# A change to a kernel

A Trainium2 kernel in raw Bass. Each change is traced through the code before it is run; then its result is given, and at the end why.

## The inputs

From the reference program:

~~~python
D_MODEL = 1024
BATCH = 1
SEQ = 1024
DEPTH = 1
HEAD_DIM = 64
ATTN_WIDTH = 3 * D_MODEL // 4
N_ATTN_HEADS = ATTN_WIDTH // HEAD_DIM
CONV_WIDTH = D_MODEL - ATTN_WIDTH
MIX_WIDTH = ATTN_WIDTH + CONV_WIDTH
IN_WIDTH = 4 * ATTN_WIDTH + 4 * CONV_WIDTH
CONV_K = 3
DILATED_PATTERNS = ((128, 1), (512, 4), (2048, 16))
BLOCK = 128
ROPE_THETA = 10000.0
NORM_EPS = 1e-6
N_MEM = 256
EPS = 1e-6
MLSTM_HEADS = 4
MLSTM_HEAD_DIM = D_MODEL // MLSTM_HEADS
MLSTM_DIM = MLSTM_HEADS * MLSTM_HEAD_DIM
MLSTM_CHUNK = 128
CONV_WIDTH_2 = 4
SGU_GROUPS = 8
SGU_GROUP_DIM = D_MODEL // SGU_GROUPS
SGU_DIM = SGU_GROUPS * SGU_GROUP_DIM
SGU_CHUNK = 128
N_BRANCH = 2
IN_WIDTHS = (2 * MLSTM_DIM, MLSTM_DIM, MLSTM_DIM, MLSTM_HEADS, MLSTM_HEADS, SGU_DIM, SGU_DIM, N_BRANCH * D_MODEL)
IN_DIM = sum(IN_WIDTHS)
SPLIT_POINTS = tuple(int(s) for s in np.cumsum(IN_WIDTHS)[:-1])
XATTN_HEADS = 4
XATTN_HEAD_DIM = D_MODEL // XATTN_HEADS
XATTN_DIM = XATTN_HEADS * XATTN_HEAD_DIM
def setup_inputs(seed=0):
    out = dict(first_inputs(seed))
    for name, value in second_inputs(seed + 1).items():
        if name != "x":
            out[name + "_2"] = value
    return out
def setup_inputs(seed=0):
    import zlib
    import numpy as np
    out = dict(_drawn_inputs(seed))
    spreads = {}
    factors = {'norm_post_g': 4.059,
     'norm_mix_g_2': 3.753,
     'b_gate_2': 8.0,
     'conv_b_2': 49.031,
     'mh_norm_g_2': 6.629,
     'sgu_norm_g_2': 8.0,
     'b_s_2': 5.117,
     'norm_x_g_2': 8.0,
     'norm_mem_g_2': 8.0,
     'norm_moe_g_2': 3.042,
     'b_rg_2': 34.19,
     'b_re_2': 19.67,
     'norm_f_g_2': 7.917}
    for name, (base, spread) in spreads.items():
        noise = np.random.default_rng([zlib.crc32(name.encode()), seed]).standard_normal(out[name].shape)
        drawn = base * np.exp(spread * noise) if base else spread * noise
        out[name] = __import__('jax').numpy.asarray(drawn.astype(out[name].dtype))
    for name, factor in factors.items():
        out[name] = (out[name] * factor).astype(out[name].dtype)
    return out
~~~

## The kernel

This version passes the check below. Parts that the changes do not touch are left out, as marked.

~~~python
import math
from contextlib import ExitStack
import numpy as np
import concourse.bass as bass
from concourse import mybir
F32 = mybir.dt.float32
F32R = mybir.dt.float32r
I32 = mybir.dt.int32
U32 = mybir.dt.uint32
ALU = mybir.AluOpType
ACT = mybir.ActivationFunctionType
AX = mybir.AxisListType.X
P = 128
D = 1024
S = 1024
KC = D // P
NT = S // P
BANK = 512
# ... lines 19 to 21 left out
AW = 768
NH = AW // HD
CW = 256
SCALE = HD ** -0.5
MH, MD, MV = 4, 256, 257
NMEM = 256
# ... lines 28 to 61 left out
    return np.ascontiguousarray(np.concatenate([c[n] for n in CONST_COLS], axis=1).astype(np.float32))
class Tally:
    def __init__(self, nc, ctx, name):
        self.sem, self.n = ctx.enter_context(nc.semaphore(name)), 0
    def inc(self, ins, by=1):
# ... lines 67 to 69 left out
class Core:
    def __init__(self, nc, io, ctx):
        self.nc, self.io, self.ctx, self.in_use = nc, io, ctx, []
# ... lines 73 to 77 left out
    def sem(self, name):
        self.in_use.append(self.nc.alloc_semaphore(name=name))
        return self.in_use[-1]
    def retire_semaphores(self, keep=()):
# ... lines 82 to 96 left out
    def __init__(self, nc, stack, name, shape, side=None):
        self.hi = stack.enter_context(nc.sbuf_tensor(f"{name}_hi", shape, F32R, side=side))
        self.lo = stack.enter_context(nc.sbuf_tensor(f"{name}_lo", shape, F32R, side=side))
HEADS_OF_CHUNK = {"vo": 2, "g": 4}
class Weights:
    def __init__(self, c, stack, tag, sources, groups, R=12, pre=KC, first=None, side=None):
        nc, tag = c.nc, f"{tag}_w"
        self.c, self.tag, self.sources, self.groups, self.R, self.pre = c, tag, sources, groups, R, pre
# ... lines 105 to 111 left out
        self.done, self.freed = c.sem(f"{tag}_done"), c.sem(f"{tag}_freed")
# ... lines 113 to 117 left out
        self.first = {i: min((g for g, x in enumerate(groups) if x[0] == i), default=0) for i in range(len(sources))}
# ... lines 119 to 121 left out
        for i in range(len(sources)):
            kinds = [x[1] for x in groups if x[0] == i]
            if kinds and kinds[0] in HEADS_OF_CHUNK:
                for k in range(KC):
                    head = k // HEADS_OF_CHUNK[kinds[0]]
                    self.by_heads[KC * i + k] = max(g for g, x in enumerate(groups) if x[0] == i and x[2] == head)
            self.counted.append(self.counted[-1] + (0 if KC * i in self.by_heads else KC - 1))
    def extend(self, stack, side=None):
# ... lines 130 to 145 left out
    def load(self, sp, q0=0, q1=None):
# ... lines 147 to 174 left out
    def prepare(self, pool, n0=0, n1=None):
        for n in range(n0, self.pre if n1 is None else n1):
            self.round_hi(pool, self.c.nc.gpsimd.tensor_copy, n)
            self.take_lo(pool, self.c.nc.gpsimd.tensor_tensor, n)
# ... lines 179 to 186 left out
    def before(self, act, g):
        if g >= len(self.groups):
            return
        copy = lambda out, in_: self.c.nc.scalar.activation(out, in_, ACT.Copy)
# ... lines 191 to 196 left out
        i, kind = self.groups[g][0:2]
# ... lines 198 to 211 left out
def by_rows(w, a, b):
    return w.rearrange("(p k) n -> p k n", k=KC)[:, :, a:b]
def by_chunks(w, a, b):
    return w.rearrange("(k p) n -> p k n", p=P)[:, :, a:b]
# ... lines 216 to 220 left out
class Banks:
    N = 4
# ... lines 223 to 231 left out
        i, kind, a, w, t = weights.groups[g]
# ... lines 233 to 241 left out
def matmul_groups(pe, weights, hT, ps, n_banks, span=None, begun=0):
# ... lines 243 to 245 left out
    for g in span or range(len(weights.groups)):
        i, kind, a, w, t = weights.groups[g]
# ... lines 248 to 268 left out
        ins.then_inc(weights.done, 1)
        yield g
def first_weights(c, stack):
    w = c.io["w_in"]
    qk_cols, v_at, g_at, c_at = 2 * AW, 2 * AW, 3 * AW, 4 * AW
# ... lines 274 to 287 stand in the diff
        sources.append(([by_rows(w, i * BANK, (i + 1) * BANK)], BANK))
    at["v"] = len(groups)
    for a, wd in ((0, BANK), (BANK, AW - BANK)):
        groups += [(len(sources), "rows", 0, wd, t) for t in range(NT)]
        sources.append(([by_rows(w, v_at + a, v_at + a + wd)], wd))
# ... lines 293 to 306 left out
    weights = Weights(c, stack, "p1", sources, groups, R=11, pre=0)
    weights.at = at
    return weights
class HeadBuffers:
    def __init__(self, c, stack):
        nc = c.nc
        with nc.sbuf_tensor("conv_z", [P, 4, S], F32) as self.conv_z:
            pass
        first = stack.enter_context(nc.sbuf_tensor("att_qk_first", [P, 2, S], F32))
        self.logc = stack.enter_context(nc.sbuf_tensor("logc", [P, S], F32))[:, :]
        self.scales = stack.enter_context(nc.sbuf_tensor("att_scales", [P, 2, BANK], F32))
        self.v_rows = stack.enter_context(nc.sbuf_tensor("att_v", [P, 2, 2 * BANK], F32))
# ... lines 319 to 324 left out
    def load_qk(self, engine, hp, q_dram, k_dram):
        b = hp % 2
        engine.dma_start(self.qk[b][:, 0, :], q_dram[hp]).then_inc(self.qk_in[b], 16)
        engine.dma_start(self.qk[b][:, 1, :], k_dram[hp]).then_inc(self.qk_in[b], 16)
# ... lines 329 to 331 left out
def memory_products(pe, weights, kT, vT, ps, n_banks, span):
    for g in span:
        i, kind, a, w, t = weights.groups[g]
# ... lines 335 to 355 left out
        ins.then_inc(weights.done, 1)
        yield g
def project_first(c, weights, hT, q_dram, k_dram, v_dram, mixT, heads, vo_dram, g_dram):
    nc, io = c.nc, c.io
    groups, at = weights.groups, weights.at
    n_vo, n_0 = at["vo"], at["q"]
    n_qk, n_v, n_c = at["v"], at["conv"], at["gate"]
# ... lines 363 to 369 stand in the diff
    n_xs, n_x, n_sq, n_gain = mixT[:, 0:2, :], mixT[:, 2:2 + SLOTS, :], mixT[:, 6, :], mixT[:, 7, :]
    m_x = n_x[:, SLOTS - TM:SLOTS, :]
    with ExitStack() as s:
# ... lines 373 to 376 left out
        rms_ready, scaled, turned = c.sem("n1_rms"), c.sem("n1_scaled"), c.sem("n1_turned")
        rounded, rest, eps_ready = c.sem("n1_rounded"), c.sem("n1_rest"), c.sem("n1_eps")
        m_ss = s.enter_context(nc.sbuf_tensor("nm_ss", [P, 3, TM], F32))
# ... lines 380 to 386 stand in the diff
        cw = s.enter_context(nc.sbuf_tensor("conv_taps", [P, 3, CW // P], F32))
        cz, v_sb = heads.conv_z, heads.v_rows
        cu = s.enter_context(nc.sbuf_tensor("conv_u", [P, S + 2], F32))
        ps = s.enter_context(nc.psum_tensor("p1_ps", [P, NB, BANK], F32))
        pt = s.enter_context(nc.psum_tensor("p1_pt", [P, 2, BANK], F32))
        qk_sb = s.enter_context(nc.sbuf_tensor("p1_qk", [P, 2, BANK // P, P], F32))
        tables_in = c.sem("rope_tables_in")
        done, freed = weights.done, weights.freed
# ... lines 395 to 400 left out
        m_junk = qk_sb[:, :, :, :].rearrange("p a j n -> p (a j n)")
# ... lines 402 to 408 stand in the diff
                def load_rows(t):
# ... lines 410 to 417 stand in the diff
                sp.dma_start(n_gain, io["norm_pre_g"].partition_broadcast(P)).then_inc(g_in, 16)
                weights.load(sp, 2, 4)
                sp.dma_start(c.small[:, P:], io["consts"][:, P:CONST_AT["cos"]]).then_inc(c.const_rest, 16)
                for t in range(TM):
                    sp.wait_ge(m_scaled, t + 1)
                    load_rows(SLOTS - TM + t)
                weights.load(sp, 4, 2 * (n_src + 1))
# ... lines 425 to 427 left out
                weights.load(sp, 2 * (n_src + 1))
                sp.wait_ge(c.const_rest, 16)
# ... lines 430 to 437 stand in the diff
                heads.load_v(sp, 0, v_dram)
            @block.gpsimd
            def _(pool):
                a = CONST_AT["cos"]
                pool.dma_start(cs[:, :], io["consts"][:, a:a + 2 * NT * 32]).then_inc(tables_in, 16)
                for j in range(CW // P):
                    with nc.allow_non_contiguous_dma(reason="a few hundred taps, once"):
# ... lines 445 to 460 stand in the diff
            def _(pe):
                def turn(g):
# ... lines 463 to 465 left out
                    for j in range(BANK // P):
                        ins = pe.transpose(pt[:, g % 2, j * P:(j + 1) * P], rot[:, g % 2, j * P:(j + 1) * P],
                                           c.const("ident"))
                    ins.then_inc(rot_turned, 1)
                def turn_rows(t):
# ... lines 471 to 475 left out
                    ins.then_inc(turned, 1)
# ... lines 477 to 482 left out
                pe.wait_ge(m_rest, TM)
# ... lines 484 to 498 left out
            def _(dve):
# ... lines 500 to 513 left out
                def rotate(g):
# ... lines 515 to 527 left out
                    dve.wait_ge(freed, n_0 + g + 1)
# ... lines 529 to 538 left out
                dve.wait_ge(m_gain_in, 16)
                for t in range(TM):
                    dve.wait_ge(m_in[t], 16)
# ... lines 542 to 549 left out
                for g in range(n_0):
# ... lines 551 to 556 left out
                    if g < n_vo:
                        half, j = (kT, g) if g < KC else (vT, g - KC)
# ... lines 559 to 569 stand in the diff
                        take_low_rows(t - 1)
                    if t == 2:
# ... lines 572 to 575 left out
                for g in range(NT - 2, n_qk - n_0):
# ... lines 577 to 590 left out
            def _(act):
                def keep(g):
                    i, t = g // NT, g % NT
                    act.wait_ge(rot_turned, g + 1)
                    if g >= 2:
                        act.wait_ge(qk_out[g % 2], 32 * (g // 2))
                    nc.scalar.activation(qk_sb[:, g % 2, :, :], pt[:, g % 2, :].rearrange("p (j n) -> p j n", j=4),
                                         ACT.Copy).then_inc(rot_kept, 1)
                    act.wait_ge(rot_kept, g + 1)
                    for a in range(2):
                        chunk = 4 * i + 2 * a
                        dst = q_dram if chunk < AW // P else k_dram
                        act.dma_start(dst[chunk % (AW // P):chunk % (AW // P) + 2, :, t * P:(t + 1) * P
                                          ].rearrange("j p n -> p j n"),
                                      qk_sb[:, g % 2, 2 * a:2 * a + 2, :]).then_inc(qk_out[g % 2], 16)
# ... lines 606 to 610 left out
                                         bias=eps[:, :]).then_inc(rms_ready, 1)
                def take_high_rows(t):
# ... lines 613 to 618 stand in the diff
                    act.wait_ge(m_in[t], 16)
                    c.astep(act, nc.scalar.activation(m_junk, m_x[:, t, :], ACT.Square, accum_out=m_ss[:, 0, t:t + 1]))
                    nc.scalar.activation(m_ss[:, 1, t:t + 1], m_ss[:, 0, t:t + 1], ACT.Sqrt, scale=1.0 / D,
                                         bias=eps[:, :]).then_inc(m_rms, 1)
                for t in range(TM):
                    act.wait_ge(m_turned, t + 1)
                    nc.scalar.activation(mnT.hi[:, :, t * P:(t + 1) * P], m_pt[t].rearrange("p (k n) -> p k n", k=KC),
                                         ACT.Copy).then_inc(m_rounded, 1)
                for g in range(n_0):
# ... lines 628 to 631 left out
                        take_high_rows(0 if g == 10 else 1)
                    if g < n_vo:
# ... lines 634 to 645 stand in the diff
                        take_high_rows(t - 1)
                    if t == 4:
                        weights.before(act, n_0)
                    if t >= 3:
                        keep(t - 3)
                take_high_rows(NT - 1)
# ... lines 652 to 659 stand in the diff
                    if g > n_qk:
                        weights.before(act, g)
                    act.wait_ge(done, g + 1)
                    if g < n_v:
# ... lines 664 to 666 left out
                        nc.scalar.activation(v_sb[:, m % 2, 0:wd], ps[:, g % NB, 0:wd], ACT.Copy).then_inc(freed, 1)
# ... lines 668 to 678 left out
                    if g < n_v:
                        act.wait_ge(freed, g + 1)
                        act.dma_start(v_rows[t, :, a:a + wd], v_sb[:, m % 2, 0:wd]).then_inc(v_out[m % 2], 16)
                    else:
                        ins.then_inc(freed, 1)
def attention(c, heads, q_dram, k_dram, v_dram, mixT, next_weights):
    nc, io = c.nc, c.io
    HALF, PAIRS = NT // 2, NH // 2
# ... lines 687 to 713 left out
    with ExitStack() as s:
# ... lines 715 to 727 left out
        turned, kept = c.sem("att_turned"), [c.sem(f"att_kept{k}") for k in range(2)]
# ... lines 729 to 742 left out
        with nc.Block() as block:
# ... lines 744 to 830 left out
            def _(dve):
# ... lines 832 to 844 left out
                def keep(n):
                    at = first_column(n)
                    dve.wait_ge(turned, 2 * n + 1)
                    if n >= RING:
                        dve.wait_ge(summed, n - RING + 1)
                    nc.vector.tensor_copy(pT[:, n % RING, 0, at:], ps_t[:, 0, at:]).then_inc(kept[0], 1)
# ... lines 851 to 876 left out
            def _(act):
# ... lines 878 to 883 left out
                def keep(n):
                    at = first_column(n)
                    act.wait_ge(turned, 2 * n + 2)
                    if n >= RING:
                        act.wait_ge(summed, n - RING + 1)
                    nc.scalar.activation(pT[:, n % RING, 1, at:], ps_t[:, 1, at:], ACT.Copy).then_inc(kept[1], 1)
# ... lines 890 to 909 left out
    sources = [([by_chunks(w, n * BANK, (n + 1) * BANK)], BANK) for n in range(2)]
    return Weights(c, stack, tag, sources, [], R=2 * KC, pre=2 * KC, side="right")
# ... lines 912 to 915 left out
        self.m_hi = stack.enter_context(nc.sbuf_tensor(f"{tag}_m_hi", [P, 2, KC, P], F32R, side="right"))
        self.ps = ps
        self.done, self.rounded, self.rest = c.sem(f"{tag}_done"), c.sem(f"{tag}_rounded"), c.sem(f"{tag}_rest")
# ... lines 919 to 930 left out
def project_out(c, tag, weights, plain, cols, src, dst, gain, hT_lo=None, post_gain=None, next_weights=None,
# ... lines 932 to 934 left out
    with ExitStack() as s:
        m_hi = begun.m_hi if begun else s.enter_context(nc.sbuf_tensor(f"{tag}_m_hi", [P, 2, KC, P], F32R, side="right"))
        x = begun.x if begun else s.enter_context(nc.sbuf_tensor(f"{tag}_x", [P, 2, D], F32, side="right"))
        xs = s.enter_context(nc.sbuf_tensor(f"{tag}_xs", [P, D], F32, side="right"))
        junk = s.enter_context(nc.sbuf_tensor(f"{tag}_junk", [P, D], F32, side="right"))
        g = s.enter_context(nc.sbuf_tensor(f"{tag}_g", [P, D], F32, side="right"))
        if post_gain is not None:
            pg = s.enter_context(nc.sbuf_tensor(f"{tag}_pg", [P, D], F32, side="right"))
        ss = s.enter_context(nc.sbuf_tensor(f"{tag}_ss", [P, 6, NT], F32, side="right"))
        eps = s.enter_context(nc.sbuf_tensor(f"{tag}_eps", [P, 1], F32, side="right"))
# ... lines 945 to 950 left out
        pt = s.enter_context(nc.psum_tensor(f"{tag}_pt", [P, D], F32))
# ... lines 952 to 954 left out
        if begun:
            done, rounded, rest, first_hi, first_lo = begun.done, begun.rounded, begun.rest, begun.first_hi, begun.first_lo
        else:
            done, rounded, rest = c.sem(f"{tag}_done"), c.sem(f"{tag}_rounded"), c.sem(f"{tag}_rest")
            first_hi, first_lo = c.sem(f"{tag}_first_hi"), c.sem(f"{tag}_first_lo")
        rms_ready, scaled, turned = c.sem(f"{tag}_rms"), c.sem(f"{tag}_scaled"), c.sem(f"{tag}_turned")
# ... lines 961 to 1105 left out
    sources = [([by_rows(w, at + n * BANK, at + (n + 1) * BANK)], BANK) for n in range(D // BANK)]
    groups = [(panel0 + n, "rows", 0, BANK, t) for n in range(D // BANK) for t in range(NT)]
# ... lines 1108 to 1110 left out
    sources, groups = [], []
    for at in (SV_AT, U_AT, GB_AT):
        a, b = row_panels(w, at, len(sources))
        sources, groups = sources + a, groups + b
# ... lines 1115 to 1129 left out
def spatial_gate(c, weights, hT, ps, yb_dram, y_out):
    nc, io = c.nc, c.io
    groups = weights.groups
    span, halves, chunks = weights.part(*SGU_PANELS)
    per = len(span) // 3
    NB = 4
    yb_t = yb_dram.rearrange("(t p) d -> t p d", p=P)
    with ExitStack() as s:
        sv = s.enter_context(nc.sbuf_tensor("sgu_v", [P, NT, D], F32))
        gb = s.enter_context(nc.sbuf_tensor("sgu_gate", [P, NB, BANK], F32))
# ... lines 1140 to 1147 left out
        done, freed = weights.done, weights.freed
# ... lines 1149 to 1244 left out
def output_gate(c, weights, hT, ps, og_dram, y_out, out):
    nc, io = c.nc, c.io
    groups = weights.groups
    span, halves, chunks = weights.part(*GATE_PANELS)
    NB = 4
# ... lines 1250 to 1255 left out
        done, freed = weights.done, weights.freed
# ... lines 1257 to 1314 left out
class FirstChunk:
    def __init__(self, c, stack):
        self.qk = stack.enter_context(c.nc.sbuf_tensor("ml_qk_first", [P, 2 * KC, P], F32, side="right"))
        self.v = stack.enter_context(c.nc.sbuf_tensor("ml_v_first", [P, MH, MV], F32, side="right"))
        stack.enter_context(c.nc.sbuf_tensor("ml_v_rest", [P, ALIGN - MH * MV % ALIGN - 4], F32, side="right"))
# ... lines 1320 to 1336 left out
    def keep(self, engine):
        for n in range(2):
            engine.dma_start(self.dram[:, n, :, :].rearrange("t h n -> h t n"),
                             self.rows(n).rearrange("h (t n) -> h t n", t=NT)).then_inc(self.kept, 16)
# ... lines 1341 to 1347 left out
def project_qkv(c, weights, hT, ps, qk_dram, v_dram, wide_rows, chunks, cols, decay, og_out):
    nc, io = c.nc, c.io
    w = io["w_in_2"]
    groups = weights.groups
    span, halves, chunks_ = weights.part(*QKV_PANELS)
    NB, NSUB, TAPS = 4, 2 * D // P, 4
# ... lines 1354 to 1357 left out
    with ExitStack() as s:
        rows = s.enter_context(nc.sbuf_tensor("ml_rows", [MH, 4, S], F32))
        m = s.enter_context(nc.sbuf_tensor("ml_m", [MH, NT + 1], F32))
        dec = s.enter_context(nc.sbuf_tensor("ml_decay", [MH, NT], F32))
        v_sb = s.enter_context(nc.sbuf_tensor("qkv_v", [P, 2, BANK], F32))
# ... lines 1363 to 1374 left out
        done, freed, if_done = weights.done, weights.freed, c.sem("if_done")
# ... lines 1376 to 1378 left out
        diffs, row_weights, turned = c.sem("ml_diffs"), c.sem("ml_weights"), c.sem("ml_turned")
# ... lines 1380 to 1558 left out
def mlstm(c, qk_dram, v_dram, v_out, wide_rows, chunks, cols, decay, og_dram, yb_dram, mT, next_weights, out, out_cols):
    nc, io = c.nc, c.io
    og_t, yb_t = og_dram.rearrange("(t p) d -> t p d", p=P), yb_dram.rearrange("(t p) d -> t p d", p=P)
    R = MD ** -0.5
    with ExitStack() as s:
# ... lines 1564 to 1599 left out
        with nc.Block() as block:
# ... lines 1601 to 1721 left out
            def _(dve):
# ... lines 1723 to 1747 left out
                def head(t, h):
                    u = MH * t + h
                    dve.wait_ge(n_done, u + 1)
                    n = p_n[:, u % 2, :]
                    if u >= 1:
                        dve.wait_ge(h_ready, u)
                    c.vstep(dve, nc.vector.tensor_scalar(den[:, 0:1], n[:, MD:MV], -1.0, cols[:, t, C_FLOOR, h:h + 1],
                                                         ALU.mult, ALU.max))
                    c.vstep(dve, nc.vector.tensor_tensor(den[:, 0:1], n[:, MD:MV], den[:, 0:1], ALU.max))
                    c.vstep(dve, nc.vector.reciprocal(den[:, 1:2], den[:, 0:1]))
                    if t >= 2 and h == 0:
                        dve.wait_ge(m_turned, t - 1)
                    nc.vector.tensor_scalar(hh[:, t % 2, h * MD:(h + 1) * MD], n[:, 0:MD], den[:, 1:2], None, ALU.mult
                                            ).then_inc(h_ready, 1)
                    if t == NT - 1:
                        return
                    dve.wait_ge(c_done, u + 1)
                    sh = st[:, h, :, :]
                    nc.vector.scalar_tensor_tensor(sh, sh, decay[:, h, t:t + 1], p_c[:, :, 0:MV], ALU.mult, ALU.add
                                                   ).then_inc(c_ready, 1)
# ... lines 1768 to 1815 left out
            def _(act):
# ... lines 1817 to 1832 left out
                def keep_mixed(t):
                    act.wait_ge(m_turned, t + 1)
                    nc.scalar.activation(mT[:, :, t * P:(t + 1) * P], p_t[:, :].rearrange("p (k n) -> p k n", k=KC),
                                         ACT.Copy).then_inc(m_kept, 1)
                def out_high(t, signal):
                    act.wait_ge(m_kept, t + 1)
                    act.wait_ge(c_done, MH * (NT - 2))
                    nc.scalar.activation(out.m_hi[:, t, :, :], mT[:, :, t * P:(t + 1) * P], ACT.Copy).then_inc(signal, 1)
# ... lines 1841 to 1866 left out
def memory_weights(c, stack, g_dram):
    sources = [([g_dram[pair]], BANK) for pair in range(2)]
    groups = [(pair, "rows", 0, BANK, t) for pair in range(2) for t in range(NT)]
    return Weights(c, stack, "p3", sources, groups, pre=4, first=4)
# ... lines 1871 to 1878 stand in the diff
    def multiply(self, pe, cols):
# ... lines 1880 to 1884 left out
def memory_attention(c, weights, hT, ps, pT, cols, begun):
    nc, groups, out_w = c.nc, weights.groups, begun.weights
# ... lines 1887 to 1893 stand in the diff
        done, freed = weights.done, weights.freed
        def tile(buffer, t):
            return buffer[:, :, t * P:(t + 1) * P]
        def head(h):
            return slice(h * NMEM, (h + 1) * NMEM)
        with nc.Block() as block:
            @block.sync
            def _(sp):
                weights.load(sp, 2)
                for q in range(2):
                    sp.wait_ge(weights.lo_done, 4 * (q + 3))
                    out_w.load(sp, q, q + 1)
                out_w.load(sp, 2)
            @block.gpsimd
            def _(pool):
                weights.take_los(pool, (KC, weights.n_chunks))
                for t in range(NT):
# ... lines 1911 to 1917 stand in the diff
                    pe.wait_ge(normed, i + 1)
# ... lines 1919 to 1925 stand in the diff
                    if g >= 2:
                        turn(g - 2)
                turn(N - 2)
                begun.multiply(pe, cols)
                turn(N - 1)
            @block.vector
            def _(dve):
                def normalize(i):
# ... lines 1934 to 1940 stand in the diff
                for g in range(N):
                    dve.wait_ge(done, g + 1)
                    c.vstep(dve, nc.vector.tensor_reduce(mx[:, 0, g, :], ps(g).rearrange("p (h m) -> p h m", h=2), AX,
                                                         ALU.max))
                    nc.vector.tensor_scalar(mx[:, 1, g, :], mx[:, 0, g, :], -R, None, ALU.mult).then_inc(maxed, 1)
                    if g >= 1:
                        normalize(g - 1)
                    if g == N - 2:
# ... lines 1949 to 1953 left out
            def _(act):
                def keep(i):
                    act.wait_ge(turned, i + 1)
                    panel, t = divmod(i, NT)
                    out = tile(pT, t)[:, MP:KC, :] if panel else tile(first, t)
                    nc.scalar.activation(out, pt[:, i % 2, :].rearrange("p (b n) -> p b n", b=MP), ACT.Copy
                                         ).then_inc(kept, 1)
                def round_hi(t):
                    act.wait_ge(moved, t + 1)
                    act.wait_ge(kept, NT + t + 1)
                    nc.scalar.activation(begun.m_hi[:, t, :, :], tile(pT, t), ACT.Copy
                                         ).then_inc(begun.rounded if t else begun.first_hi, 1)
# ... lines 1966 to 1983 stand in the diff
    with c.nc.allow_non_contiguous_dma(reason="36 columns, once"):
        sp.dma_start(wr[:, :, 0:NG], by_rows(io["w_rg_2"], 0, NG)).then_inc(w_in, 16)
        sp.dma_start(wr[:, :, NG:], by_rows(io["w_re_2"], 0, NE)).then_inc(w_in, 16)
    sp.dma_start(bias[:, 0:NG], io["b_rg_2"].partition_broadcast(P)).then_inc(w_in, 16)
    sp.dma_start(bias[:, NG:], io["b_re_2"].partition_broadcast(P)).then_inc(w_in, 16)
# ... lines 1989 to 1991 left out
            return s.enter_context(nc.sbuf_tensor(f"rt_{name}", [P] + shape, dt, side="right"))[:]
# ... lines 1993 to 2013 left out
        self.none, self.row = self.all[:, spare:spare + NE], self.all[:, spare + NE:spare + 2 * NE]
# ... lines 2015 to 2023 left out
def routed_rows(c, begun, plain, cols, src, dst, keep, gain, wr, g_cols, bias, pl, tb, expert_weights, gates,
# ... lines 2025 to 2029 left out
    weights, m_hi, rounded = begun.weights, begun.m_hi, begun.rounded
    iota32 = c.const("iota32").rearrange("p (t e) -> p t e", t=NT)
    with ExitStack() as s:
# ... lines 2033 to 2038 left out
        ps = begun.ps, s.enter_context(nc.psum_tensor("o3_ps_second", [P, 2, BANK], F32))
        pt = s.enter_context(nc.psum_tensor("o3_pt", [P, D], F32))
# ... lines 2041 to 2048 left out
    router_ready, filled, cleared, chosen, ranked, placed, tabled, slots, pre, expd = (c.sem(f"rt_{n}") for n in (
# ... lines 2050 to 2086 left out
        expert_weights.load(sp, 1, down=False)
        sp.wait_ge(first_rows, 16)
        expert_weights.load(sp, 0, up=False)
        expert_weights.load(sp, 1, up=False)
# ... lines 2091 to 2100 left out
        nc.gpsimd.tensor_copy(earlier, c.const("before")).then_inc(filled, 1)
# ... lines 2102 to 2112 left out
    def rows_pe(pe):
# ... lines 2114 to 2142 left out
        for t in range(NT):
# ... lines 2144 to 2154 left out
            multiply(t, 1, KC // 2, KC).then_inc(done, 1)
# ... lines 2156 to 2174 left out
    def rows_act(act):
        def round_hi(t):
            if t >= 2:
                act.wait_ge(done, t - 1)
            nc.scalar.activation(m_hi[:, t % 2, :, :], tile(plain, t), ACT.Copy).then_inc(rounded, 1)
        def take_columns(t):
            act.wait_ge(turned, t + 1)
            nc.scalar.activation(tile(plain, t), pt[:, :].rearrange("p (k n) -> p k n", k=KC), ACT.Copy
                                 ).then_inc(columns, 1)
        def root_of_mean(t):
            act.wait_ge(y_ready, t + 1)
# ... lines 2186 to 2192 stand in the diff
            if t >= 1:
                take_columns(t - 1)
            act.wait_ge(done, t + 1)
# ... lines 2196 to 2199 left out
    def gates_act(act):
        act.wait_ge(pre, 1)
        nc.scalar.activation(tb.e4, tb.e4, ACT.Exp).then_inc(expd, 1)
        act.wait_ge(pre, 2)
        nc.scalar.activation(tb.v2, tb.v2, ACT.Exp).then_inc(expd, 1)
# ... lines 2205 to 2208 left out
    def rows_dve(dve):
# ... lines 2210 to 2226 left out
        def select(t0, t1):
# ... lines 2228 to 2244 left out
                ins.then_inc(chosen, 1)
            for k in range(2):
# ... lines 2247 to 2253 stand in the diff
            V.tensor_copy(tb.tokrow[:, k, :, 0], c.const("tokid"))
            V.tensor_scalar(tb.tokrow[:, k, :, 1], c.const("tokid"), float(S * k), None, ALU.add)
# ... lines 2256 to 2258 left out
        for t in range(NT):
            dve.wait_ge(done, t + 1)
            dve.wait_ge(x_in[t % 2], 16 * (t // 2 + 1))
            V.tensor_tensor(x[:, t % 2, :], rows(t), x[:, t % 2, :], ALU.add).then_inc(y_ready, 1)
            if t == NT - 1:
                logits(t - 1)
                for half in range(2):
                    dve.wait_ge(*((turned, NT) if half else (turned_half, 1)))
# ... lines 2267 to 2376 left out
    def allocate(self, stack, j, up=False, down=False):
# ... lines 2378 to 2386 left out
    def load(self, sp, b, up_lo=None, down_lo=None, up=True, down=True):
# ... lines 2388 to 2403 left out
def experts(c, weights, xn, y_rows, slot_token, slot_row, n_rest, xg, x3, tail, gates, out, routing):
    nc = c.nc
    KF, HALF, RING, NB = FF // P, KC // 2 * FF, 4, NE + 1
# ... lines 2407 to 2732 left out
    nc, io = c.nc, c.io
# ... lines 2734 to 2807 left out
class Halves:
    def __init__(self, hi, lo):
# ... lines 2810 to 2816 stand in the diff
    def scratch(name, rows):
        return nc.dram_tensor(name, (rows, D), F32, kind="Internal").ap()
    x1, x2, x3, xn = (scratch(f"{n}_rows", S) for n in ("x1", "x2", "x3", "xn"))
    og, yb, y_rows = scratch("og_rows", S), scratch("yb_rows", S), scratch("y_rows", 2 * S)
    q1, k1, v1 = (nc.dram_tensor(n, shape, F32, kind="Internal").ap()
                  for n, shape in (("q1_columns", (AW // P, P, S)), ("k1_columns", (AW // P, P, S)),
                                   ("v1_rows", (S, AW))))
    qk2, v2 = (nc.dram_tensor(n, shape, F32, kind="Internal").ap()
# ... lines 2825 to 2831 stand in the diff
            return ctx.enter_context(nc.sbuf_tensor(name, shape, dt))
# ... lines 2833 to 2835 left out
        with ExitStack() as late:
            with ExitStack() as front:
                front.enter_context(nc.sbuf_tensor("right_rest", [P, ALIGN - 8], F32, side="right"))
# ... lines 2839 to 2843 left out
                with ExitStack() as left:
# ... lines 2845 to 2871 left out
                    rows.enter_context(nc.sbuf_tensor("ml_decays_rest", [P, LINE - MH * NT], F32, side="right"))
# ... lines 2873 to 2905 left out
def kernel(**inputs):
# ... lines 2907 to 2909 left out
    arrays = {}
    for name in INS:
# ... lines 2912 to 2919 stand in the diff
    build(nc, io)
    r = run(nc, [arrays], core_ids=[0])
    return r.results[0]["out"].reshape(1, S, D)
~~~

## The check

Each version is built for the chip and then run in the instruction-level simulator with its race detector on. The run must end, and the outputs must be finite and agree with the reference within bounds. A version can fail by a data race, a semaphore race, a deadlock, NaN or inf, wrong values, a read of memory that it has not written, or a refusal by the build. The simulator fills memory that was never written with NaN and refuses most reads of bytes that still belong to an earlier tile.

## Change 1, to the kernel above

~~~diff
--- before.py
+++ after.py
@@ -274,14 +274,14 @@
     sources, groups, at = [], [], {}
     for n in range(2 * D // BANK):
         groups += [(len(sources), "cols", sub * P, NMEM, 0) for sub in range(BANK // P)]
-        sources.append(([by_rows(c.io["w_xkv_2"], n * BANK, (n + 1) * BANK)], BANK))
+        sources.append(([c.io["w_xkv_panels"][n]], BANK))
     at["vo"] = len(groups)
     for n in range(D // BANK):
         groups += [(len(sources), "vo", h, BANK, m) for h in range(D // MD) for m in range(NMEM // P)]
-        sources.append(([by_chunks(c.io["w_xo_2"], n * BANK, (n + 1) * BANK)], BANK))
+        sources.append(([c.io["w_xo_panels"][n]], BANK))
     for n in range(D // BANK):
         groups += [(len(sources), "g", pair, BANK, kk) for pair in range(2) for kk in range(BANK // P)]
-        sources.append(([by_chunks(c.io["w_xq_T"], n * BANK, (n + 1) * BANK)], BANK))
+        sources.append(([c.io["w_xq_T_panels"][n]], BANK))
     at["q"] = len(groups)
     for i in range(qk_cols // BANK):
         groups += [(len(sources), "rows", 0, BANK, t) for t in range(NT)]
@@ -363,7 +363,7 @@
     n_src = groups[n_0][0]
     mem_t = io["mem_2"].rearrange("(t p) d -> t p d", p=P)
     vT, kT, mnT = (Halves(hT.hi[:, :, a:a + NMEM], hT.lo[:, :, a:a + NMEM]) for a in range(NMEM, S, NMEM))
-    TM = NMEM // P
+    TM, PAIRS = NMEM // P, 4
     v_rows = v_dram.rearrange("(t p) d -> t p d", p=P)
     x_t = io["x"].rearrange("(t p) d -> t p d", p=P)
     NB, SLOTS = 4, 4
@@ -380,7 +380,7 @@
         m_rms, m_scaled, m_turned, m_rounded, m_rest, halves_hi = (c.sem(f"nm_{n}") for n in (
             "rms", "scaled", "turned", "rounded", "rest", "halves_hi"))
         m_in, m_gain_in = [c.sem(f"nm_in{t}") for t in range(TM)], c.sem("nm_gain_in")
-        m_out = [c.sem(f"nm_out{b}") for b in range(NB)]
+        m_out = [c.sem(f"nm_out{b}") for b in range(PAIRS)]
         cs = s.enter_context(nc.sbuf_tensor("rope_cs", [P, 2 * NT * 32], F32))
         rot = s.enter_context(nc.sbuf_tensor("rope_rot", [P, 2, BANK], F32))
         rb = s.enter_context(nc.sbuf_tensor("rope_b", [P, BANK], F32))
@@ -402,7 +402,17 @@
         m_gain = rot[:, :, :].rearrange("p a n -> p (a n)")
         m_pt = pn[:, :], pt[:, :, :].rearrange("p a n -> p (a n)")
         def staged(g):
-            return v_sb[:, g % NB // 2, g % 2 * BANK:(g % 2 + 1) * BANK]
+            u = g - n_vo
+            return cz[:, u // 2 % PAIRS, u % 2 * BANK:(u % 2 + 1) * BANK]
+        def stored(u):
+            return m_out[u % PAIRS], 16 * (u // PAIRS + 1)
+        def evict(engine, copy, g):
+            u = (g - n_vo) // 2
+            engine.wait_ge(done, g + 1)
+            engine.wait_ge(freed, g)
+            if u >= PAIRS:
+                engine.wait_ge(*stored(u - PAIRS))
+            copy(staged(g), ps[:, g % NB, :]).then_inc(freed, 1)
         with nc.Block() as block:
             @block.sync
             def _(sp):
@@ -410,8 +420,6 @@
                     sp.dma_start(n_x[:, t % SLOTS, :], x_t[t]).then_inc(x_in[t % SLOTS], 16)
                 sp.dma_start(m_x[:, 0, :], mem_t[0]).then_inc(m_in[0], 16)
                 sp.dma_start(c.const("ident"), c.const_dram("ident")).then_inc(c.const_in, 16)
-                sp.dma_start(m_x[:, 1, :], mem_t[1]).then_inc(m_in[1], 16)
-                sp.dma_start(m_gain, io["norm_mem_g_2"].partition_broadcast(P)).then_inc(m_gain_in, 16)
                 weights.load(sp, 0, 2)
                 for t in range(SLOTS - TM):
                     load_rows(t)
@@ -430,8 +438,8 @@
                 for b in range(2):
                     sp.wait_ge(qk_out[b], 32 * (n_qk - n_0) // 2)
                     sp.wait_ge(v_out[b], 16 * (n_v - n_qk) // 2)
-                for b in range(NB):
-                    sp.wait_ge(m_out[b], 16 * (n_0 - n_vo) // NB)
+                for u in range((n_0 - n_vo) // 2 - PAIRS, (n_0 - n_vo) // 2):
+                    sp.wait_ge(*stored(u))
                 sp.wait_ge(conv_done, CW // P)
                 heads.load_qk(sp, 0, q_dram, k_dram)
                 sp.dma_start(heads.logc, c.const_dram("logc")).then_inc(heads.logc_in, 16)
@@ -445,16 +453,16 @@
                         pool.dma_start(cw[:, :, j:j + 1],
                                        io["conv_w"][:, j * P:(j + 1) * P].rearrange("j (c o) -> c j o", o=1)
                                        ).then_inc(tables_in, 16)
-                for g in range(n_vo, n_0):
+                for u in range((n_0 - n_vo) // 2):
+                    g = n_vo + 2 * u
                     i, kind, a, wd, t = groups[g]
-                    panel = i - groups[n_vo if kind == "vo" else n_0 - 1][0] + (kind == "g")
                     if kind == "vo":
-                        row = (2 * a + t) * P
-                        dst = vo_dram[row:row + P, panel * BANK:(panel + 1) * BANK]
+                        dst = vo_dram[i - groups[n_vo][0], :, 2 * a:2 * a + 2, :]
                     else:
-                        dst = g_dram[a, :, BANK // P * panel + t, :]
-                    pool.wait_ge(freed, g + 1)
-                    pool.dma_start(dst, staged(g)).then_inc(m_out[g % NB], 16)
+                        k = BANK // P * (i - n_src + 2) + t
+                        dst = g_dram[a, :, k:k + 2, :]
+                    pool.wait_ge(freed, g + 2)
+                    pool.dma_start(dst, cz[:, u % PAIRS, :].rearrange("p (k n) -> p k n", k=2)).then_inc(stored(u)[0], 16)
                 pool.wait_ge(weights.lo_done, KC * (n_src + 1))
                 weights.take_los(pool, (KC * (n_src + 1), weights.n_chunks))
             @block.tensor
@@ -559,11 +567,8 @@
                         dve.wait_ge(halves_hi, g + 1)
                         nc.vector.tensor_tensor(half.lo[:, j, :], ps[:, g % NB, 0:NMEM], half.hi[:, j, :].bitcast(F32),
                                                 ALU.subtract).then_inc(freed, 1)
-                    elif groups[g][1] == "g":
-                        dve.wait_ge(done, g + 1)
-                        dve.wait_ge(freed, g)
-                        dve.wait_ge(m_out[g % NB], 16 * ((g - n_vo) // NB))
-                        nc.vector.tensor_copy(staged(g), ps[:, g % NB, :]).then_inc(freed, 1)
+                    elif g % 2:
+                        evict(dve, nc.vector.tensor_copy, g)
                 for t in range(2, NT):
                     scale_rows(t)
                     if t >= 3:
@@ -613,6 +618,8 @@
                     act.wait_ge(turned, t + 1)
                     nc.scalar.activation(hT.hi[:, :, t * P:(t + 1) * P], pn[:, :].rearrange("p (k n) -> p k n", k=KC),
                                          ACT.Copy).then_inc(rounded, 1)
+                act.dma_start(m_gain, io["norm_mem_g_2"].partition_broadcast(P)).then_inc(m_gain_in, 16)
+                act.dma_start(m_x[:, 1, :], mem_t[1]).then_inc(m_in[1], 16)
                 act.wait_ge(eps_ready, 1)
                 c.astep(act, nc.scalar.activation(ss[:, 1, 0:1], eps[:, :], ACT.Sqrt))
                 for t in range(TM):
@@ -634,12 +641,8 @@
                         half, j = (kT, g) if g < KC else (vT, g - KC)
                         act.wait_ge(done, g + 1)
                         nc.scalar.activation(half.hi[:, j, :], ps[:, g % NB, 0:NMEM], ACT.Copy).then_inc(halves_hi, 1)
-                    elif groups[g][1] == "vo":
-                        act.wait_ge(done, g + 1)
-                        if g - n_vo >= NB:
-                            act.wait_ge(m_out[g % NB], 16 * ((g - n_vo) // NB))
-                        act.wait_ge(freed, g)
-                        nc.scalar.activation(staged(g), ps[:, g % NB, :], ACT.Copy).then_inc(freed, 1)
+                    elif g % 2 == 0:
+                        evict(act, lambda out, in_: nc.scalar.activation(out, in_, ACT.Copy), g)
                 for t in range(2, NT):
                     measure_rows(t)
                     if t >= 3:
@@ -652,8 +655,8 @@
                 for g in range(NT - 3, n_qk - n_0):
                     weights.before(act, n_0 + g + 1)
                     keep(g)
-                for b in range(NB):
-                    act.wait_ge(m_out[b], 16 * (n_0 - n_vo) // NB)
+                for u in range((n_0 - n_vo) // 2 - PAIRS, (n_0 - n_vo) // 2):
+                    act.wait_ge(*stored(u))
                 act.wait_ge(freed, n_qk)
                 for g in range(n_qk, len(groups)):
                     i, kind, a, wd, t = groups[g]
@@ -1871,8 +1874,8 @@
 class LastOutStart:
     def __init__(self, c, stack, w):
         nc = c.nc
-        sources = [([by_chunks(w, n * BANK, (n + 1) * BANK)], BANK) for n in range(2)]
-        self.weights = Weights(c, stack, "o3", sources, [], R=2 * KC, pre=KC, first=KC, side="right")
+        self.weights = Weights(c, stack, "o3", [([w[n]], BANK) for n in range(2)], [], R=2 * KC, pre=KC + 3, first=KC + 3,
+                               side="right")
         self.m_hi = stack.enter_context(nc.sbuf_tensor("o3_m_hi", [P, 2, KC, P], F32R, side="right"))
         self.ps = stack.enter_context(nc.psum_tensor("o3_ps_first", [P, 2, BANK], F32, side="right"))
         self.rounded, self.first_hi, self.first_lo = c.sem("o3_rounded"), c.sem("o3_first_hi"), c.sem("o3_first_lo")
@@ -1887,7 +1890,7 @@
     N, NB, MP, R = len(groups), 4, BANK // P, MD ** -0.5
     with ExitStack() as s:
         first = s.enter_context(nc.sbuf_tensor("xa_first", [P, MP, S], F32))
-        pr = s.enter_context(nc.sbuf_tensor("xa_p", [P, 3, BANK], F32))
+        pr = s.enter_context(nc.sbuf_tensor("xa_p", [P, 2, BANK], F32))
         mx = s.enter_context(nc.sbuf_tensor("xa_max", [P, 4, N, 2], F32))
         pt = s.enter_context(nc.psum_tensor("xa_pt", [P, 2, BANK], F32))
         maxed, normed, turned, kept, moved = (c.sem(f"xa_{n}") for n in ("maxed", "normed", "turned", "kept", "moved"))
@@ -1911,7 +1914,7 @@
                     pool.wait_ge(kept, t + 1)
                     pool.wait_ge(done, NT + t + 1)
                     nc.gpsimd.tensor_copy(tile(pT, t)[:, 0:MP, :], tile(first, t)).then_inc(moved, 1)
-                    out_w.prepare(pool, t, t + 1)
+                    out_w.prepare(pool, out_w.pre * t // NT, out_w.pre * (t + 1) // NT)
             @block.tensor
             def _(pe):
                 def turn(i):
@@ -1919,7 +1922,7 @@
                     if i >= 2:
                         pe.wait_ge(kept, i - 1)
                     for b in range(MP):
-                        ins = pe.transpose(pt[:, i % 2, b * P:(b + 1) * P], pr[:, i % 3, b * P:(b + 1) * P],
+                        ins = pe.transpose(pt[:, i % 2, b * P:(b + 1) * P], pr[:, i % 2, b * P:(b + 1) * P],
                                            c.const("ident"))
                     ins.then_inc(turned, 1)
                 for g in matmul_groups(pe, weights, hT, ps, NB, begun=2):
@@ -1934,7 +1937,7 @@
                     dve.wait_ge(freed, i + 1)
                     c.vstep(dve, nc.vector.reciprocal(mx[:, 3, i, :], mx[:, 2, i, :]))
                     for h in range(2):
-                        ins = nc.vector.tensor_scalar(pr[:, i % 3, head(h)], pr[:, i % 3, head(h)], mx[:, 3, i, h:h + 1],
+                        ins = nc.vector.tensor_scalar(pr[:, i % 2, head(h)], pr[:, i % 2, head(h)], mx[:, 3, i, h:h + 1],
                                                       None, ALU.mult)
                     ins.then_inc(normed, 1)
                 weights.take_first_los(dve)
@@ -1966,18 +1969,18 @@
                 weights.before(act, 0)
                 for g in range(N):
                     act.wait_ge(maxed, g + 1)
-                    if g >= 3:
-                        act.wait_ge(turned, g - 2)
+                    if g >= 2:
+                        act.wait_ge(turned, g - 1)
                     for h in range(2):
-                        ins = nc.scalar.activation(pr[:, g % 3, head(h)], ps(g)[:, head(h)], ACT.Exp,
+                        ins = nc.scalar.activation(pr[:, g % 2, head(h)], ps(g)[:, head(h)], ACT.Exp,
                                                    bias=mx[:, 1, g, h:h + 1], scale=R, accum_out=mx[:, 2, g, h:h + 1])
                     ins.then_inc(freed, 1)
-                    if g >= 3:
-                        keep(g - 3)
+                    if g >= 2:
+                        keep(g - 2)
                     if g in (N - 4, N - 3):
                         round_hi(g - N + 4)
                     weights.before(act, g + 1)
-                for i in range(N - 3, N):
+                for i in range(N - 2, N):
                     keep(i)
 def load_router(c, sp, wr, bias, w_in):
     io = c.io
@@ -2186,7 +2189,7 @@
             c.astep(act, nc.scalar.activation(junk[:, :], x[:, t % 2, :], ACT.Square, accum_out=ss[:, 0, t:t + 1]))
             nc.scalar.activation(ss[:, 1, t:t + 1], ss[:, 0, t:t + 1], ACT.Sqrt, scale=1.0 / D, bias=eps[:, :]
                                  ).then_inc(rms_ready, 1)
-        for n in range(KC, 2 * KC):
+        for n in range(weights.pre, 2 * KC):
             weights.round_hi(act, lambda out, in_: nc.scalar.activation(out, in_, ACT.Copy), n)
         act.wait_ge(eps_ready, 1)
         for t in range(NT):
@@ -2247,7 +2250,7 @@
                 V.scalar_tensor_tensor(d2[:, k, at, 0, :], bc(c.const("tokid")[:, at], NE), 1.0, tb.both[:, k, at, :],
                                        ALU.add, ALU.mult)
             V.tensor_copy(d2[:, 1, at, 1, :], oh2)
-        for n in range(KC, 2 * KC):
+        for n in range(weights.pre, 2 * KC):
             weights.take_lo(dve, V.tensor_tensor, n)
         V.memset(eps[:, :], EPS).then_inc(eps_ready, 1)
         for k in range(2):
@@ -2810,7 +2813,7 @@
         self.hi, self.lo = hi, lo
 INS = ["x", "norm_pre_g", "w_in", "conv_w", "w_out", "norm_post_g", "mem_2", "norm_mix_g_2", "w_in_2", "b_gate_2",
        "b_if_2", "conv_w_2", "conv_b_2", "mh_norm_g_2", "sgu_norm_g_2", "b_s_2", "w_out_2", "norm_x_g_2",
-       "norm_mem_g_2", "w_xkv_2", "w_xo_2", "norm_moe_g_2", "w_rg_2", "b_rg_2", "w_re_2", "b_re_2", "w1_2",
+       "norm_mem_g_2", "norm_moe_g_2", "w_rg_2", "b_rg_2", "w_re_2", "b_re_2", "w1_2",
        "w3_2", "w2_2", "norm_f_g_2"]
 WHOLE = {"norm_pre_g", "w_in", "conv_w", "w_out", "norm_post_g", "norm_f_g_2"}
 def build(nc, io):
@@ -2825,7 +2828,7 @@
                for n, shape in (("qk2_columns", (NT, P, 2 * KC, P)), ("v2_rows", (S, D))))
     ext_rows = nc.dram_tensor("left_over_rows", (NEXTRA * P, 2), I32, kind="Internal").ap()
     score_w = nc.dram_tensor("memory_score_weights", (2, P, KC, BANK), F32, kind="Internal").ap()
-    value_w = scratch("memory_value_weights", D)
+    value_w = nc.dram_tensor("memory_value_weights", (2, P, KC, BANK), F32, kind="Internal").ap()
     with ExitStack() as ctx:
         c = Core(nc, io, ctx)
         def table(name, shape, dt=I32):
@@ -2912,8 +2915,11 @@
         a = np.asarray(inputs[name])
         arrays[name] = np.ascontiguousarray(a if name in WHOLE else a[0])
     arrays["w_s_T"] = np.ascontiguousarray(np.asarray(inputs["w_s_2"])[0].transpose(0, 2, 1))
-    arrays["w_xq_T"] = np.ascontiguousarray(
-        np.asarray(inputs["w_xq_2"])[0].reshape(P, KC, D).transpose(2, 1, 0).reshape(D, D))
+    wq, wkv, wo = (np.asarray(inputs[n])[0] for n in ("w_xq_2", "w_xkv_2", "w_xo_2"))
+    wq_T = wq.reshape(P, KC, D).transpose(2, 1, 0).reshape(D, D)
+    arrays["w_xkv_panels"] = np.ascontiguousarray(wkv.reshape(P, KC, 2 * D // BANK, BANK).transpose(2, 0, 1, 3))
+    for name, w in (("w_xo_panels", wo), ("w_xq_T_panels", wq_T)):
+        arrays[name] = np.ascontiguousarray(w.reshape(KC, P, D // BANK, BANK).transpose(2, 1, 0, 3))
     arrays["consts"] = shape_constants()
     io = {n: nc.dram_tensor(n, a.shape, mybir.dt.from_np(a.dtype), kind="ExternalInput").ap() for n, a in arrays.items()}
     io["out"] = nc.dram_tensor("out", (S, D), F32, kind="ExternalOutput").ap()
~~~

### Trace

1. Hunks in order.
 - Weight sources: `w_xkv`, `w_xo` and `w_xq_T` become host-made panels.
 - Constants: `PAIRS = 4`, with `m_out` sized by it.
 - Staging moves from `v_sb` to `cz`. `stored` and `evict` are new.
 - SP loses two loads (`m_x[:, 1]`, `m_gain`), which ACT gains.
 - SP and ACT final waits on `m_out` are reworded.
 - Pool stores pairs of groups, 16 DMAs in place of 32.
 - DVE evicts odd groups and ACT even ones.
 - `LastOutStart`: sources `w[n]`, `pre` and `first` go from 8 to 11.
 - `xa_p`: 3 slots to 2, with new indices in PE, DVE and ACT.
 - Pool's `prepare` is split unevenly. Both remaining loops start at `weights.pre`.
 - `INS` loses two names, `value_w` takes a new shape, and the host arrays change.

2. Panel values. The old kv source was `by_rows`, row p*8+k, columns n*512 onward. The host does `reshape(P, KC, 4, BANK).transpose(2, 0, 1, 3)`, giving [n][p][k][col], the same element. The old xo source was `by_chunks`, row k*128+p. `reshape(KC, P, 2, BANK).transpose(2, 1, 0, 3)` gives [n][p][k][col]. `wq_T` is the old array before panelling. Each `[n]` is [P, 8, 512], the shape the rearranged views had. All three names enter `arrays` before `io` is built. The values match.

3. Group numbers. kv: 4 sources of 4 groups, so `n_vo` = 16. vo: 2 × 4 × 2 = 16 groups. g: 2 × 2 × 4 = 16. So `n_0` = 48, `n_src` = 8, and g sources are 6 and 7. Pairs: u = 0..15, and each starts at even g.

4. Does each pair land correctly? u=0: g=16, h=0, m=0 and 1; destination `vo_dram[0, :, 0:2, :]`. The old row (2a+t)*128+p in panel 0 is now [0, p, 2a+t, :], the same element under `by_chunks`. u=7: g=30, i=5, h=3, destination [1, :, 6:8, :]. u=8: g=32, i=6, a=0, t=0, k = 4*(6-8+2)+0 = 0. u=11: a=1, t=2, k=2:4. u=15: i=7, t=2, k = 6, `[1, :, 6:8, :]`. The source `cz[:, u % 4, :]` splits into 2 × 512, and `staged` puts even g in the first half and odd g in the second. Shapes agree, and partitions stay in dim 0.

5. Can a slot be overwritten before its store ends? `evict` for u ≥ 4 waits `stored(u - 4)`. u=4 waits `m_out[0]` ≥ 16; u=15 waits `m_out[3]` ≥ 48. Both engines make this wait for their own half. A later store on the same semaphore is issued only after `pool.wait_ge(freed, g + 2)`, which follows both evictions, so two stores never share a semaphore in flight. The Trainium skill's DMA page warns about exactly such sharing. It is closed by `engine.wait_ge(*stored(u - PAIRS))`.

6. `freed` order. ACT g=16 waits `freed` ≥ 16, reached by DVE's sixteen increments. DVE g=17 waits 17, ACT g=18 waits 18, and so on to DVE g=47 at 47. Each increment follows the one before, so no wait has two possible fillers. Pool's wait for g+2 covers both writers by that chain. PSUM: ACT reads banks 0 and 2, DVE banks 1 and 3, each after `done` ≥ g+1.

7. What else lives in `conv_z`? It spans 4*1024*4 = 16384 bytes, freed at once and overlaid by `att_qk_first` (8192), `logc` (4096) and `att_scales` (4096). `v_rows` starts after it. SP writes `qk` and `logc` only after `stored(12..15)`, meaning all four semaphores ≥ 64; there are 4 stores × 16 on each. ACT waits for the same before its v, conv and gate groups, and those start after `n_qk`. DVE's convolution lines are left out; they consume what ACT produces in these groups. No printed early writer of `cz` exists. Staging no longer touches `v_sb`.

8. Can ACT and DVE now block each other in the first loop? Formerly DVE skipped vo groups and ACT skipped g groups. Now both walk in step. ACT has `take_high_rows(0 if g == 10 else 1)` at g=10 and one other g on left-out lines; DVE has left-out lines 551 to 556. A cycle would arise if either engine waited before evicting g for something the other does after g+1. No printed line shows one. A group's weights are needed before `done`, and the kv phase already made both engines walk together. The Pool stores depend only on `freed`. The point stays open on unseen lines.

9. Moved loads. ACT issues `m_gain` and `m_x[:, 1]` before its first wait, so no earlier ACT work holds them. `m_gain` aliases `rot`, whose first `rotate` use comes after the memory norm. DVE waits `m_gain_in` and `m_in[t]`; ACT waits `m_in[t]`. SP's `load_rows(3)` into the same slot still waits `m_scaled` ≥ 2. Each semaphore has one DMA. A broadcast load on ACT is an ordinary hardware-generated copy.

10. `pr` with two slots, N = 16. ACT g=2 waits `turned` ≥ 1, which is turn(0), issued by PE after matmul group 2. Group 2 needs nothing from ACT that waits on turns. Middle, g=9: ACT waits `turned` ≥ 8, turn(7), after matmul 9. That matmul needs weights rounded no later than ACT g=6 and a bank freed by exp 5. turn(7) needs `normed` 8, and DVE does normalize(7) in its trip 8 after `freed` ≥ 8. No cycle. Last, g=15: waits `turned` ≥ 14, and PE runs turn(13) after matmul 15.

11. Does `keep` still cover everything? The loop keeps 0..13 and the tail 14 and 15. turn(i) waits `kept` ≥ i-1, and ACT does keep(i-2) at its trip i. `round_hi(0)` at g=12 waits `kept` ≥ 9, with 11 kept by then. At g=13 it needs 10, with 12 kept. PE's `begun.multiply` sits before turn(15), and both `round_hi` calls come before keep(14), so it is fed.

12. Prepare ranges: 11*t//8 gives 0,1,2,4,5,6,8,9,11. Chunks 0..10 each appear once. Chunk 7 is ready in t=5, whose `done` wait is 14. Then `range(11, 16)` on ACT and DVE finishes, each chunk once. `moved` ≥ 2 follows prepare of chunk 0, loaded after `lo_done` ≥ 12, which the vector and Pool lows reach.

13. What does `first=KC + 3` alter? Lines 105 to 117 and 130 to 174 are left out. It may size buffers held early, and three 512-column slots are 2048 bytes each per half. Shrinking `xa_p` frees 2048. The total cannot be formed. A load of four chunks, 8..11, could straddle 11; that too is unseen. `pre` and `first` move together, as before.

14. `value_w` readers: `LastOutStart` now takes `w[n]`, [P, 8, 512]. The call is not printed, but its old `by_chunks(w, ...)` needed the two-dimensional tensor that changed with it. No printed use of `io["w_xkv_2"]` or `io["w_xo_2"]` remains.

15. Weighing. No fault follows from printed lines. The riskiest new access is the staging in `cz`, closed by `stored(u - PAIRS)` in `evict` and by the waits on `stored(12..15)`. What remains are unseen ones: space or slot layout from `first` = 11 (a build refusal), and the lockstep of ACT and DVE around the hidden row work (a deadlock). The forecast is a pass.

Verdict before the run: it passes the check (chance of passing: 77 in 100).

### Result

The version passed the check.

## Why change 1 passed

A near version failed with a data race:

~~~text
RaceCondition: Single-core race (core 0)
WRITE(conv_z) without proper synchronization with prior op READ(conv_z) that updates nm_out0 to 64, but this WRITE only waited on nm_out0 >= 48. The prior op is SDMA packets on SWDGE queue 0 (qPoolDynamic) engines 0,1,2,3,4,5,6,7,8,9,10,11,12,13,14,15 (#15 on engine 0).
Prior Instruction I-192 :  PL DMACopy wait:S[p1_w_freed]>=42 out=[dt.float32@memory_score_weights_set+2048:[[4096, 128], [1, 1024]]] in=[dt.float32@conv_z_set:[[4096, 128], [1, 1024]]] queue=qPoolDynamic mode=Copy oob_is_err=True cce_op=AluOpType.bypass single_packet=False ant_dge_precooked=False  update:S[nm_out0]+=16
[cut]
~~~

From that version to this one:

~~~diff
--- before.py
+++ after.py
@@ -656,4 +656,6 @@
                     weights.before(act, n_0 + g + 1)
                     keep(g)
+                for u in range((n_0 - n_vo) // 2 - PAIRS, (n_0 - n_vo) // 2):
+                    act.wait_ge(*stored(u))
                 act.wait_ge(freed, n_qk)
                 for g in range(n_qk, len(groups)):
@@ -1974,10 +1976,10 @@
                                                    bias=mx[:, 1, g, h:h + 1], scale=R, accum_out=mx[:, 2, g, h:h + 1])
                     ins.then_inc(freed, 1)
-                    if g >= 3:
-                        keep(g - 3)
+                    if g >= 2:
+                        keep(g - 2)
                     if g in (N - 4, N - 3):
                         round_hi(g - N + 4)
                     weights.before(act, g + 1)
-                for i in range(N - 3, N):
+                for i in range(N - 2, N):
                     keep(i)
 def load_router(c, sp, wr, bias, w_in):
~~~

The likeliest place to break is the second life of `conv_z`. Change 1 stages the `vo` and `g` groups there, and Pool's DMAs read it until `stored(u)` is met; later the convolution uses the same buffer.

The near version's prior read is I-192. Its wait on `p1_w_freed` >= 42 makes g = 40 and u = 12. With k = 4 the offset is 4 * 512 = 2048, as printed. That store reads slot 0 and lifts `nm_out0` to 64. The unsynchronized write had waited only for 48. That is what `evict` asks for at u = 12: `stored(8)` is `m_out[0]` at 48. The writer's line is cut from the message; it is likely ACT's convolution copy, whose lines are left out.

`act.wait_ge(freed, n_qk)` does not help, since `freed` counts evictions from PSUM, not finished stores. The added loop over `stored(12)` to `stored(15)` makes ACT wait for 64 on all four `m_out` semaphores before its v, conv and gate groups. Inside the staging phase, `engine.wait_ge(*stored(u - PAIRS))` does the same for each slot.

The deciding rule is in the message: a write needs proper synchronization with the prior DMA read, here a wait for the value that this read brings. The Trainium skill's DMA page agrees that the completion semaphore gives the ordering.

On a chip. No chip run of this version is shown, and a pass in the simulator leaves that open.

The trace in hindsight. The forecast was right. Step 7 decided it, with step 5: all four `m_out` semaphores must reach 64 before ACT's later groups, and `evict` guards each slot before that. Step 8 left the lockstep of ACT and DVE open on left-out lines, step 13 guessed at what `first` sizes and at a load straddling chunk 11, and step 14 did not see the call that passes `w`. The pass settles these for the build and the simulator: no deadlock, no refusal for space, values within bounds. Step 7 also left DVE's convolution lines unseen; no race was reported there.

To carry over. When a change stages DMA stores in a buffer that a later phase of the same block writes, check that the later writer is ordered after the last store of every slot, by its own wait or through another engine's; a count of evictions alone, or the previous round's store count, does not cover it.
